# A change to a kernel

A Trainium2 kernel in raw Bass. Each change is traced through the code before it is run; then its result is given, and at the end why.

## The inputs

From the reference program:

~~~python
D_MODEL = 1024
BATCH = 1
SEQ = 256
DEPTH = 1
DEC_BATCH = 1
DEC_SEQ = 1024
PAST_LEN = 256
GRID_W = 64
EPS = 1e-6
D_HY = 512
HY_SHORT = 3
N_BANDS = 8
FILT_EMB = 1 + 2 * N_BANDS
FILT_HID = 64
DECAY_SLOW = -math.log(1e-2) / 1.5
DECAY_FAST = -math.log(1e-2) / 0.3
D_FN = 512
N_FN_GROUPS = 4
FN_GROUP = D_FN // N_FN_GROUPS
D_RG = 1024
N_RG_BLOCKS = 8
RG_BLOCK = D_RG // N_RG_BLOCKS
RG_CONV = 4
RG_C = 8.0
D_FF = -(-8 * D_MODEL // (3 * 256)) * 256
D_IN = 3 * D_HY + D_FN + 2 * D_RG + 3 * D_MODEL
SPLITS = (3 * D_HY, 3 * D_HY + D_FN, 3 * D_HY + D_FN + D_RG, 3 * D_HY + D_FN + 2 * D_RG)
kernel_name = 'hybrid_hyena_fnet_rglru_prefix_step'
_drawn_inputs = setup_inputs
def setup_inputs(seed: int = 0) -> dict:
    key = jax.random.key(seed)
    ks = iter(jax.random.split(key, 48))
    def nrm(shape, scale):
        return jax.random.normal(next(ks), shape, jnp.float32) * scale
    D = D_MODEL
    lam_u = jax.random.uniform(next(ks), (DEPTH, 2, D_RG), jnp.float32, 0.9, 0.999)
    return {
        'x_prompt': nrm((BATCH, SEQ, D), 1.0),
        'x_sample': nrm((DEC_BATCH, DEC_SEQ, D), 1.0),
        'c': nrm((DEC_BATCH, D), 1.0),
        'state_rglru': nrm((DEC_BATCH, DEPTH, 2, D_RG), 0.5),
        'c_ctx': nrm((D,), 1.0),
        'norm1_g': 1.0 + nrm((DEPTH, D), 0.02),
        'norm2_g': 1.0 + nrm((DEPTH, D), 0.02),
        'w_ada': nrm((DEPTH, D, 6 * D), 0.5 * D ** -0.5),
        'b_ada': nrm((DEPTH, 6 * D), 0.01),
        'w_in': nrm((DEPTH, D, D_IN), D ** -0.5),
        'hy_conv_w': nrm((DEPTH, HY_SHORT, 3 * D_HY), HY_SHORT ** -0.5),
        'hy_conv_b': nrm((DEPTH, 3 * D_HY), 0.01),
        'hy_f_w1': nrm((DEPTH, FILT_EMB, FILT_HID), FILT_EMB ** -0.5),
        'hy_f_b1': nrm((DEPTH, FILT_HID), 0.1),
        'hy_f_w2': nrm((DEPTH, FILT_HID, FILT_HID), FILT_HID ** -0.5),
        'hy_f_b2': nrm((DEPTH, FILT_HID), 0.1),
        'hy_f_w3': nrm((DEPTH, FILT_HID, 4 * D_HY), FILT_HID ** -0.5),
        'hy_f_freq': 1.0 + nrm((DEPTH, FILT_HID), 0.1),
        'hy_bias': nrm((DEPTH, 2, D_HY), 0.1),
        'w_a': nrm((DEPTH, D_HY, D), D_HY ** -0.5),
        'w_b': nrm((DEPTH, D_FN, D), D_FN ** -0.5),
        'rg_conv_w': nrm((DEPTH, RG_CONV, D_RG), RG_CONV ** -0.5),
        'rg_conv_b': nrm((DEPTH, D_RG), 0.01),
        'rg_wr': nrm((DEPTH, 2, N_RG_BLOCKS, RG_BLOCK, RG_BLOCK), RG_BLOCK ** -0.5),
        'rg_br': nrm((DEPTH, 2, D_RG), 0.01),
        'rg_wi': nrm((DEPTH, 2, N_RG_BLOCKS, RG_BLOCK, RG_BLOCK), RG_BLOCK ** -0.5),
        'rg_bi': nrm((DEPTH, 2, D_RG), 0.01),
        'rg_lam': jnp.log(lam_u) - jnp.log1p(-lam_u),
        'w_c': nrm((DEPTH, D_RG, D), D_RG ** -0.5),
        'w_o': nrm((DEPTH, D, D), D ** -0.5),
        'w_gu': nrm((DEPTH, D, 2 * D_FF), D ** -0.5),
        'w_down': nrm((DEPTH, D_FF, D), D_FF ** -0.5),
        'final_g': 1.0 + nrm((D,), 0.02),
    }
def setup_inputs(seed=0):
    import zlib
    import numpy as np
    out = dict(_drawn_inputs(seed))
    spreads = {}
    factors = {'state_rglru': 8.0,
     'norm1_g': 3.687,
     'norm2_g': 8.0,
     'rg_br': 29.325,
     'rg_bi': 26.166,
     'final_g': 7.554,
     'rg_conv_b': 6.258}
    for name, (base, spread) in spreads.items():
        noise = np.random.default_rng([zlib.crc32(name.encode()), seed]).standard_normal(out[name].shape)
        drawn = base * np.exp(spread * noise) if base else spread * noise
        out[name] = __import__('jax').numpy.asarray(drawn.astype(out[name].dtype))
    for name, factor in factors.items():
        out[name] = (out[name] * factor).astype(out[name].dtype)
    return out
~~~

## The kernel

This version passes the check below. Parts that the changes do not touch are left out, as marked.

~~~python
import math
from contextlib import ExitStack
import numpy as np
import concourse.bass as bass
from concourse import mybir
F32 = mybir.dt.float32
F32R = mybir.dt.float32r
ALU = mybir.AluOpType
ACT = mybir.ActivationFunctionType
AX_X = mybir.AxisListType.X
P = 128
D = 1024
KD = D // P
LAT, CTX = 1024, 256
T = LAT + CTX
NL, NC = LAT // P, CTX // P
NT = NL + NC
PIECES = [(0, 512, 0), (512, 1024, 0), (1024, 1280, 1)]
SEQS = [(0, LAT, 0), (LAT, T, 1)]
D_HY = 512
CH = D_HY // P
# ... lines 22 to 24 left out
RG_C = 8.0
FILT_EMB, FILT_HID = 17, 64
FH = 9 + 3
# ... lines 28 to 30 left out
ROWS_FIRST = ADA_FIRST // 2
QUAD, QUADS = 32, 4
FIRST_MIX = 3
MIX_BANKS = 5
V_N1, V_N2, V_FG, V_BADA = 0, KD, 2 * KD, 3 * KD
V_HY = V_BADA + 48
V_LAM = V_HY + 64
V_HB = V_LAM + 2 * KD
V_SEL = V_HB + 8
V_ALL = V_SEL + 2
R_CONV, R_CONVB, R_BR, R_BI, R_ST = 512, 516, 517, 519, 521
R_ALL = 523
TILES_L1, TILES_L2, TILES_L3 = 16, 16, 24
TILES_A, TILES_C, TILES_O = 4, 8, 8
L2_TILE0 = TILES_L1
# ... lines 46 to 51 stand in the diff
TWO_PI = [6.28125, 0.0019353071795864769]
ROUND = 1.5 * 2.0 ** 23
PI_BELOW = 3.1415925
SCRATCH = [("hy_s", (16, P, T)), ("k_s", (8, P, 2 * FH * P)), ("gate_s", (24, P, T)), ("za_s", (CH, P, T)),
# ... lines 56 to 133 left out
        for out, terms, first in ((w[i], terms_w, None), (x[i], terms_x, temp(12 + s))):
            sums.append((out, [(a, c) for a, c in terms if abs(c) > 1e-9], first))
    for k in range(4):
        for out, terms, first in sums:
# ... lines 138 to 151 left out
        self.eng, self.sem, self.n = eng, sem, 0
# ... lines 153 to 197 left out
def places(buf, width, first=0):
# ... lines 199 to 214 left out
        part = 0 if "re" in name else 1
# ... lines 216 to 228 left out
def build_program(nc, dr):
    ctx = ExitStack()
    with ctx:
        def sem(name):
            return ctx.enter_context(nc.semaphore(name))
        def sb(stack, name, shape, dt=F32):
            return stack.enter_context(nc.sbuf_tensor(name, shape, dt))
# ... lines 236 to 238 left out
        st = ExitStack()
# ... lines 240 to 244 left out
        h_hi = sb(ctx, "h_hi", [P, KD, T], F32R)
        h_lo = sb(ctx, "h_lo", [P, KD, T], F32R)
        vec = sb(ctx, "vec", [P, V_ALL])
        mod = sb(ctx, "mod", [P, 48, 2])
        norm_a = sb(ctx, "norm_a", [P, KD, 2])
        fin = sb(ctx, "fin", [P, KD, 2])
        ones = sb(ctx, "ones", [P, P])
        eps = sb(ctx, "eps", [P, 1])
# ... lines 253 to 256 left out
        sp_w = sb(ctx, "sp_w", [P, 6, 2 * KD])
        sp_pos = sb(ctx, "sp_pos", [P, 2 * KD])
        sp_neg = sb(ctx, "sp_neg", [P, 2 * KD])
        cvec = sb(ctx, "cvec", [P, KD, 2])
        csilu = sb(ctx, "csilu", [P, KD, QUAD])
        banks = ctx.enter_context(nc.psum_tensor("ps", [P, 8 * 512], F32))
        ps = [banks[:, 512 * b:512 * b + 512] for b in range(8)]
# ... lines 264 to 271 left out
        st = ExitStack()
        x_in = sb(st, "x_in", [P, KD, T])
        x_sq_sum = sb(st, "x_sq_sum", [P, T])
        x_sq = [sb(st, f"x_sq{s}", [P, T]) for s in range(2)]
        f_bias = sb(st, "f_bias", [P, 2])
        u_t = [sb(st, f"u_t{s}", [P, 512]) for s in range(2)]
        rstd_col = sb(st, "rstd_col", [P, 2 * NT])
# ... lines 279 to 283 left out
        st = ExitStack()
# ... lines 285 to 295 left out
        st = ExitStack()
# ... lines 297 to 306 left out
        st = ExitStack()
# ... lines 308 to 315 left out
        st = ExitStack()
# ... lines 317 to 328 left out
        st.close()
        low_stack = ExitStack()
        z2_hi = sb(low_stack, "z2_hi", [P, 4, T], F32R)
        z2_lo = sb(low_stack, "z2_lo", [P, 4, T], F32R)
# ... lines 333 to 340 stand in the diff
            return side[k % 2][:, a:e]
        st = ExitStack()
        act_hi = sb(st, "act_hi", [P, 2, T], F32R)
        act_lo = sb(st, "act_lo", [P, 2, T], F32R)
        st.close()
        low_stack.close()
# ... lines 347 to 352 stand in the diff
        sq_end = sil
        sq_end_sum = [w_raw[0][:, 0:512], w_raw[0][:, 512:1024], w_raw[1][:, 0:256]]
        vec_in, consts_in, cvec_in = sem("vec_in"), sem("consts_in"), sem("cvec_in")
# ... lines 356 to 364 left out
        side_in = [sem(f"side_in{s}") for s in range(2)]
# ... lines 366 to 370 left out
        split_done = sem("split_done")
        proj_done = [sem(f"proj_done{b}") for b in range(3)]
        proj_free = [sem(f"proj_free{b}") for b in range(3)]
        mix_done = [sem(f"mix_done{b}") for b in range(MIX_BANKS)]
        mix_free = [sem(f"mix_free{b}") for b in range(MIX_BANKS)]
# ... lines 376 to 383 left out
        sp_ready = sem("sp_ready")
        sp_e, sp_l = sem("sp_e"), sem("sp_l")
        sq_ready = sem("sq_ready")
        x_sq_summed = sem("x_sq_summed")
# ... lines 388 to 393 stand in the diff
        ss_ready = sem("ss_ready")
# ... lines 395 to 403 left out
        z_ready = sem("z_ready")
# ... lines 405 to 410 stand in the diff
        f_free = [sem(f"f_free{b}") for b in range(8)]
# ... lines 412 to 415 left out
        FILT_UNIT = (0, 1, 2, 4, 5, 6)
        SQUARES_UNIT = 3
        ROW_UNIT = tuple(range(7, 7 + 2 * ROWS_FIRST, 2))
        TURN_UNIT = tuple(range(8, 8 + 2 * ROWS_FIRST, 2))
        u_setup = MixUnits([0] * MIX_BANKS, 6 + 1 + 2 * ROWS_FIRST)
# ... lines 421 to 426 left out
        out_base = u3.after(CH)
        NORM_BANKS = (1, 2, 3)
        def mix(b):
            return ps[FIRST_MIX + b]
# ... lines 431 to 440 left out
        def _(sp):
            def load_tile(t, slot):
                sp.dma_start(w_raw[slot][:], stream[t]).then_inc(raw_in[slot], 16)
            def load_ahead(t, slot):
                sp.wait_ge(split_done, t + 1)
                load_tile(t + 2, slot)
# ... lines 447 to 528 left out
            def l3_pass(c, last):
                t = 6 * c + L3_TILE0
                for order in range(2):
# ... lines 532 to 537 left out
                    for g in range(3):
# ... lines 539 to 543 left out
                        sp.dma_start(dr["gate_s"][6 * c + j], g_st[:]).then_inc(gate_stored, 16)
# ... lines 545 to 550 left out
            with sp.Fori(0, CH - 1) as c:
                l3_pass(c, False)
            l3_pass(CH - 1, True)
            load_z(3, dr["zb_s"][3])
# ... lines 555 to 561 stand in the diff
                    sp.wait_ge(side_used, n - 9)
                sp.dma_start(side[n % 2][:], src).then_inc(side_in[n % 2], 16)
# ... lines 564 to 570 stand in the diff
                if n % 2:
                    load_ahead(OUT_TILE0 + (n - 5) // 2, (n - 5) // 2 % 2)
            for n in range(12, 16):
                load_z(n, z_src[n])
            for n in range(8):
                load_side(8 + n, gate_src[8 + n])
                load_ahead(OUT_TILE0 + 4 + n, n % 2)
            for n in range(8):
# ... lines 579 to 587 stand in the diff
            for p, (a, e, _) in enumerate(PIECES):
                sp.wait_ge(y_out, KD * (p + 1))
                sp.dma_start(dr["y"][:, :, a:e], x1[:, :, a:e]).then_inc(y_stored, 16)
# ... lines 591 to 593 left out
        def _(pool):
            nc.gpsimd.memset(csilu[:, :, 2:QUAD], 0.0).then_inc(csilu_set, 1)
            nc.gpsimd.memset(ones[:], 1.0).then_inc(consts_set, 1)
            nc.gpsimd.memset(eps[:], EPS).then_inc(consts_set, 1)
# ... lines 598 to 601 left out
            def split(t, slot, hi, lo):
                pool.wait_ge(raw_in[slot % 2], t * 8 + (16 - 8 * (slot % 2)))
                nc.gpsimd.tensor_tensor(hi[:], w_raw[slot % 2][:], zero_col[:].to_broadcast([P, D]),
                                        ALU.add).then_inc(pool_step, 1)
                pool.wait_ge(pool_step, t + 1)
                nc.gpsimd.tensor_tensor(lo[:], w_raw[slot % 2][:], hi[:].bitcast(F32),
                                        ALU.subtract).then_inc(split_done, 1)
            split(0, 0, w_hi[0], w_lo[0])
            split(1, 1, w_hi[1], w_lo[1])
            with pool.Fori(1, OUT_TILE0 // 2 + 1) as m:
# ... lines 612 to 625 stand in the diff
                         (f_done[7], 6 * s), (f_done[7], 6 * s)]
                for q in range(FFN_TILES):
                    pool.wait_ge(*frees[q])
                    split(FFN_TILES * s + (MIX_TILES + q), q, wf_hi[q], wf_lo[q])
        @block.tensor
        def _(pe):
            mm = nc.tensor.matmul
            def split_product(out, w_pair, x_pair, first, last):
                mm(out, w_pair[0], x_pair[0], start=first, stop=False)
                mm(out, w_pair[0], x_pair[1], start=False, stop=False)
                return mm(out, w_pair[1], x_pair[0], start=False, stop=last)
# ... lines 637 to 651 left out
            def mix_unit(units, it, j):
                b = units.bank(j)
                pe.wait_ge(mix_free[b], units.nth(it, j))
                return mix(b), mix_done[b]
# ... lines 656 to 664 left out
            def ada_turn_unit(units, it, j, rows, at, width):
                out, done = mix_unit(units, it, j)
                pe.wait_ge(ada_row_ready, rows)
                for q in range(width // P):
                    ins = mm(out[:, 2 * q:2 * q + 2], ada_row[:, at + q * P:at + (q + 1) * P],
                             vec[:, V_SEL:V_SEL + 2], start=True, stop=True)
                ins.then_inc(done, 1)
            pe.wait_ge(filt1_in, 32)
            for j, (a, e, _) in enumerate(PIECES):
                out, done = mix_unit(u_setup, 0, FILT_UNIT[j])
                mm(out[0:FILT_HID, 0:e - a], f_w1[:, :], feats[:, a:e], start=True, stop=True).then_inc(done, 1)
            pe.wait_ge(consts_set, 3)
            pe.wait_ge(filt_in, 32)
            pe.wait_ge(sin_ready, 1)
# ... lines 679 to 696 stand in the diff
                           rstd_diag[:, a // P:e // P, :].rearrange("p t m -> p (t m)"),
                           start=True, stop=True).then_inc(proj_done[b], 1)
            def fwd_unit(units, it, j, qs, imag, a_buf, mats):
                out, done = mix_unit(units, it, j)
                for s, q in enumerate(qs):
# ... lines 702 to 842 left out
            def wide_tile(t, use, slot):
                pe.wait_ge(split_done, t + 1)
                projection(use, [(w_hi[slot], w_lo[slot])] * KD, h_pairs,
                           [slice(k * P, k * P + P) for k in range(KD)])
            pe.wait_ge(z_split, 4)
            narrow_tiles(OUT_TILE0, use0)
            pe.wait_ge(z_split, 12)
            with pe.Fori(0, 4) as m:
                for s in range(2):
# ... lines 852 to 870 stand in the diff
                            q = 2 * j + up
                            if p == 0:
                                pe.wait_ge(split_done, FFN_TILES * s + (MIX_TILES + q + 1))
                            n = 2 * (2 * p + j) + up
                            pe.wait_ge(f_free[n % 4], 3 * s + (n // 4 + 1))
                            for k in range(KD):
                                if j == 0 and up == 0:
                                    pe.wait_ge(h2_ready, KD * p + k + 1)
                                ins = split_product(ps[n % 4][:, 0:e - a],
# ... lines 880 to 885 stand in the diff
                    for m in range(KD):
# ... lines 887 to 889 left out
                        for j in range(2):
                            ins = split_product(ps[b][:, 0:e - a],
# ... lines 892 to 897 stand in the diff
                mm(ps[p][:, 0:e - a], ones[:], sq_end_sum[p], start=True, stop=True).then_inc(ms3_ready, 1)
        @block.scalar
        def _(act):
            own = Chain(act, act_step)
            fn = nc.scalar.activation
            def take_mix(units, it, j):
                b = units.bank(j)
                act.wait_ge(mix_done[b], units.nth(it, j) + 1)
                return mix(b), mix_free[b]
            def mix_taken(units, it, j):
                act.wait_ge(mix_free[units.bank(j)], units.nth(it, j) + 1)
# ... lines 909 to 913 left out
            def take_filter(layer):
# ... lines 915 to 918 left out
                for j, (a, e, _) in enumerate(PIECES):
                    src, free = take_mix(u_setup, 0, FILT_UNIT[3 * layer + j])
                    fn(arg[0:rows, a:e], src[0:rows, 0:e - a], ACT.Identity, bias=f_bias[0:rows, layer:layer + 1],
                       scale=f_vec[0:rows, 2:3]).then_inc(free, 1)
            for k in range(KD):
                act.wait_ge(x_loaded[k], 16)
                if k >= 3:
                    act.wait_ge(x_sq_summed, k - 2)
# ... lines 927 to 941 stand in the diff
                own(fn(ada_row[:, :], src[:, :], ACT.Copy))
# ... lines 943 to 948 stand in the diff
                a, e, seq = PIECES[p]
                for k in range(KD):
                    act.wait_ge(made, KD * p + k + 1)
                    fn(h_hi[:, k, a:e], u_at(k, a, e), ACT.Identity,
                       bias=mod[:, shift_chunk + k, seq:seq + 1]).then_inc(rounded, 1)
            act.wait_ge(norm_ready, 1)
# ... lines 955 to 970 stand in the diff
                act.wait_ge(proj_done[0], tile + 2)
                act.wait_ge(proj_done[1], tile + 2)
                fn(hout[s][:, 0:LAT], banks[:, 0:LAT], ACT.Identity, bias=vec[:, bass.ds(4 * tile + (V_HY + 3), 1)],
                   scale=vec[:, bass.ds(4 * tile + (V_HY + 1), 1)]).then_inc(hy_base, 1)
                act.wait_ge(vec_in, 16)
                act.wait_ge(proj_done[2], tile + 2)
                fn(hout[s][:, LAT:T], ps[2][:, 0:CTX], ACT.Identity, bias=vec[:, bass.ds(4 * tile + (V_HY + 3), 1)],
                   scale=vec[:, bass.ds(4 * tile + (V_HY + 1), 1)]).then_inc(hy_base, 1)
# ... lines 979 to 1107 left out
            for n in range(16):
                raw, loaded, count, _ = raw_z(n)
                act.wait_ge(loaded, count)
                if n == 12:
                    for b in range(3):
                        act.wait_ge(proj_done[b], use0 + 8)
                dst = h_hi[:, n - 4, :] if 4 <= n < 12 else z2_hi[:, n % 12, :]
                fn(dst, raw[:], ACT.Copy).then_inc(zhi_ready, 1)
            for b in range(3):
                act.wait_ge(proj_done[b], use0 + 16)
# ... lines 1118 to 1142 stand in the diff
                        act.wait_ge(f_done[b], 3 * s + (2 * n // 4 + 1))
                        if n >= 2 or not first:
                            pb, puse = up_bank((n - 2) % 6)
                            act.wait_ge(f_free[pb], 3 * s + (puse + 2 - (3 if n < 2 else 0)))
                        fn(sil[n % 2][:, 0:e - a], ps[b][:, 0:e - a], ACT.Silu).then_inc(f_free[b], 1)
                    if n >= 1:
                        q = n - 1
                        pb, puse = up_bank(q)
                        act.wait_ge(f_free[pb], 3 * s + (puse + 2))
                        a, e, _ = PIECES[q // 2]
                        if not first:
                            v = KD * (q // 2) + KD - 1
                            act.wait_ge(f_done[4 + v % 4], 6 * s + (v // 4 + 1 - 6))
                        fn(act_hi[:, q % 2, a:e], a32[q % 2][:, 0:e - a], ACT.Copy).then_inc(ahi_ready, 1)
# ... lines 1157 to 1175 left out
        def _(dve):
# ... lines 1177 to 1179 left out
            def take_mix(units, it, j):
                b = units.bank(j)
                dve.wait_ge(mix_done[b], units.nth(it, j) + 1)
                return mix(b), mix_free[b]
# ... lines 1184 to 1190 left out
            def sum_square(k):
                dve.wait_ge(sq_ready, k + 1)
                if k >= 2:
                    dve.wait_ge(x_sq_summed, k - 1)
                tt(x_sq_sum[:], x_sq_sum[:], x_sq[k % 2][:], ALU.add).then_inc(x_sq_summed, 1)
            def reduce_angle(layer):
                rows = P if layer else FILT_HID
                for j in range(3):
                    mix_taken(u_setup, 0, FILT_UNIT[3 * layer + j])
                x, n = arg[0:rows, :], turns[0:rows, :]
                own(ts(n, x, 1.0 / (2 * math.pi), ROUND, ALU.mult, ALU.add))
                own(ts(n, n, ROUND, None, ALU.subtract))
# ... lines 1203 to 1212 stand in the diff
            dve.wait_ge(ident_in, 16)
            tt(rstd_diag[:, :, :], ident[:, :].unsqueeze(1).to_broadcast([P, NT, P]),
               rstd_col[:, :].rearrange("p (t s) -> p t s", s=2)[:, :, 0:1].to_broadcast([P, NT, P]),
               ALU.mult).then_inc(diag_ready, 1)
            def ada_add(units, it, j, group, n):
                src, free = take_mix(units, it, j)
                tt(mod[:, bass.ds(2 * group, n), :], src[:, 0:2 * n].rearrange("p (a b) -> p a b", a=n),
                   vec[:, bass.ds(2 * group + V_BADA, n)].unsqueeze(2).to_broadcast([P, n, 2]),
# ... lines 1221 to 1254 stand in the diff
                    own.settle()
                    dve.sem_inc(proj_free[0], 1)
            def norm_scale(gain, scale_chunk):
                for s in range(2):
                    own(stt(norm_a[:, :, s], mod[:, scale_chunk:scale_chunk + KD, s], 1.0,
                            vec[:, gain:gain + KD], ALU.add, ALU.mult))
            def norm_piece(p, x, root, u_at, shift_chunk, made, rounded, ready):
                a, e, seq = PIECES[p]
                for k in range(KD + 1):
                    if k < KD:
                        if KD * p + k >= 2:
                            dve.wait_ge(ready, KD * p + k - 1)
                        stt(u_at(k, a, e), x[:, k, a:e], norm_a[:, k, seq:seq + 1], root, ALU.mult,
                            ALU.mult).then_inc(made, 1)
                    if k:
                        dve.wait_ge(rounded, KD * p + k)
                        stt(h_lo[:, k - 1, a:e], u_at(k - 1, a, e), mod[:, shift_chunk + k - 1, seq:seq + 1],
                            h_hi[:, k - 1, a:e].bitcast(F32), ALU.add, ALU.subtract).then_inc(ready, 1)
            norm_scale(V_N1, KD)
            dve.sem_inc(norm_ready, 1)
            for p, (a, e, seq) in enumerate(PIECES):
                for k in range(KD + 1):
                    n = KD * p + k
# ... lines 1278 to 1296 stand in the diff
                               ALU.subtract).then_inc(h_ready, 1)
                        else:
# ... lines 1299 to 1305 stand in the diff
                left = vec[:, bass.ds(4 * tile + V_HY, 1)]
                right = vec[:, bass.ds(4 * tile + (V_HY + 2), 1)]
                dve.wait_ge(hy_base, 2 * tile + 2)
                own.add(stt(h[:, 1:LAT], banks[:, 0:LAT - 1], left, h[:, 1:LAT], ALU.mult, ALU.add))
# ... lines 1310 to 1314 left out
                for b in range(3):
                    dve.sem_inc(proj_free[b], 1)
# ... lines 1317 to 1520 left out
            for m in range(KD):
                if m == 0:
                    dve.wait_ge(side_used, KD)
                take_branch(16 + m, m)
# ... lines 1525 to 1557 stand in the diff
                ub, un = (2 * n + 1) % 4, (2 * n + 1) // 4
# ... lines 1559 to 1564 left out
            def gated_remainder(s, n):
                a, e, _ = PIECES[n // 2]
                dve.wait_ge(ahi_ready, 6 * s + (n + 1))
                tt(act_lo[:, n % 2, a:e], a32[n % 2][:, 0:e - a], act_hi[:, n % 2, a:e].bitcast(F32),
                   ALU.subtract).then_inc(act_ready, 1)
            def add_square_end(p, k):
# ... lines 1571 to 1573 left out
                a, e, _ = PIECES[p]
                tt(sq_end_sum[p], sq_end_sum[p], sq_end[k % 2][:, 0:e - a], ALU.add).then_inc(sq3_summed, 1)
# ... lines 1576 to 1582 stand in the diff
                        gated_remainder(s, n - 1)
                dve.wait_ge(act_ready, 6 * s + 6)
                for p, (a, e, seq) in enumerate(PIECES):
                    for m in range(KD):
                        v = KD * p + m
                        b = 4 + v % 4
                        dve.wait_ge(f_done[b], 6 * s + (v // 4 + 1))
                        stt(x1[:, m, a:e], ps[b][:, 0:e - a], mod[:, 5 * KD + m, seq:seq + 1], x1[:, m, a:e],
                            ALU.mult, ALU.add).then_inc(f_free[b], 1)
                        if last and m >= 2:
                            add_square_end(p, m - 1)
                    if last:
                        add_square_end(p, KD - 1)
# ... lines 1596 to 1669 left out
    lam = np.asarray(rg_lam)[0].reshape(2, KD, P).transpose(2, 1, 0).reshape(P, 16)
# ... lines 1671 to 1673 left out
    vec = np.concatenate([columns(np.asarray(norm1_g)[0]), columns(np.asarray(norm2_g)[0]),
                          columns(np.asarray(final_g)), columns(np.asarray(b_ada)[0]), hy, lam,
                          np.asarray(hy_bias)[0].reshape(8, P).T, sel], axis=1)
# ... lines 1677 to 1706 left out
    dr = {k: nc.dram_tensor(f"in_{k}", v.shape, F32, kind="ExternalInput").ap() for k, v in arrays.items()}
    for name, shape in (("y", (P, KD, T)), ("state_out", (P, KD, 2))):
        dr[name] = nc.dram_tensor(f"out_{name}", shape, F32, kind="ExternalOutput").ap()
    for name, shape in SCRATCH:
        dr[name] = nc.dram_tensor(f"scratch_{name}", shape, F32).ap()
# ... lines 1712 to 1716 left out
~~~

## The check

Each version is built for the chip and then run in the instruction-level simulator with its race detector on. The run must end, and the outputs must be finite and agree with the reference within bounds. A version can fail by a data race, a semaphore race, a deadlock, NaN or inf, wrong values, a read of memory that it has not written, or a refusal by the build. The simulator fills memory that was never written with NaN and refuses most reads of bytes that still belong to an earlier tile. The race detector takes semaphore waits and drains, with what follows from them, as order. Queue order serves between TensorE's matmuls and transposes, except in the row-tile case below; on another engine it does not order a compute instruction's write after an earlier compute instruction's read, whatever the distance. It also counts as data races, when nothing orders them, two engines on one PSUM bank and 32-partition quadrant, reads included; two matmuls from different row tiles of one tiling mode into one bank and quadrant; and two Pool instructions in which different Q7 cores both read or both write the same 16 partitions, the cores being counted from each operand's start partition. A wait on an engine's compute instruction covers its earlier compute instructions. Most reads of SBUF or PSUM bytes last written under another tensor's name are refused, padding included.

## Change 1, to the kernel above

~~~diff
--- before.py
+++ after.py
@@ -46,6 +46,9 @@
 L3_TILE0 = L2_TILE0 + TILES_L2
 OUT_TILE0 = L3_TILE0 + TILES_L3
 MIX_TILES = OUT_TILE0 + 2 * TILES_A + TILES_C + TILES_O
+OUT_BANKS = 4
+OUT_ORDER = [list(range(KD)), list(range(KD)), list(range(1, KD)) + [0]]
+NORM_AT = [{2: (0,), 3: (1, 2), 4: (3, 4), 5: (5, 6), 6: (7, 8)}, {2: (0,), 4: (1,), 6: (2,), KD: (3, 4, 5, 6, 7, 8)}]
 FFN_STEPS = FF // 2
 FFN_TILES = 6
 N_TILES = MIX_TILES + FFN_STEPS * FFN_TILES
@@ -333,8 +336,10 @@
         x1 = sb(low_stack, "x1", [P, KD, T])
         st = ExitStack()
         side = [sb(st, f"side{s}", [P, T]) for s in range(2)]
-        sb(st, "under_g_st", [P, 1664])
+        wo_first = [sb(st, "wo_first0", [P, D], F32R)]
+        sb(st, "under_g_st", [P, 1664 - D])
         zraw = [sb(st, f"zraw{s}", [P, T]) for s in range(2)]
+        wo_first.append(sb(st, "wo_first1", [P, D], F32R))
         st.close()
         sq_o, sq_sum = zraw
         def norm2_u(k, a, e):
@@ -347,6 +352,11 @@
         st = ExitStack()
         wf_hi = list(w_hi) + [sb(st, f"wf_hi{s}", [P, D], F32R) for s in range(2, 6)]
         wf_lo = list(w_lo) + [sb(st, f"wf_lo{s}", [P, D], F32R) for s in range(2, 6)]
+        last = ExitStack()
+        wo_last = [sb(last, f"wo_last{s}", [P, D], F32R) for s in range(2)]
+        last.close()
+        wo_hi = [wo_first[0]] + wf_hi + [wo_last[0]]
+        wo_lo = [wo_first[1]] + wf_lo + [wo_last[1]]
         sil = [sb(st, f"sil{s}", [P, 512]) for s in range(2)]
         a32 = [sb(st, f"a32_{s}", [P, 512]) for s in range(2)]
         st.close()
@@ -388,6 +398,7 @@
         rms_ready, diag_ready, norm_ready = sem("rms_ready"), sem("diag_ready"), sem("norm_ready")
         f_bias_set = sem("f_bias_set")
         u_ready, hi_ready, h_ready = sem("u_ready"), sem("hi_ready"), sem("h_ready")
+        u_act = sem("u_act")
         rin_zero = sem("rin_zero")
         hy_base, hy_conved = sem("hy_base"), sem("hy_conved")
         taps_ready, taps_sq = sem("taps_ready"), sem("taps_sq")
@@ -405,6 +416,9 @@
         zhi_ready, z_split = sem("zhi_ready"), sem("z_split")
         side_used = sem("side_used")
         mhi_ready, m_split = sem("mhi_ready"), sem("m_split")
+        x_again = [sem(f"x_again{m}") for m in range(KD)]
+        o_done = [sem(f"o_done{b}") for b in range(OUT_BANKS)]
+        o_free = [sem(f"o_free{b}") for b in range(OUT_BANKS)]
         sq1_ready, sq_summed = sem("sq1_ready"), sem("sq_summed")
         u2_ready, h2_hi, h2_ready = sem("u2_ready"), sem("h2_hi"), sem("h2_ready")
         f_done = [sem(f"f_done{b}") for b in range(8)]
@@ -555,7 +569,7 @@
             sp.wait_ge(za_stored, 16 * (1 + CH))
             sp.wait_ge(gate_stored, 16 * (1 + TILES_L3))
             def load_side(n, src):
-                if 2 <= n < 10 or n >= 26:
+                if 2 <= n < 10:
                     for b in range(3):
                         sp.wait_ge(proj_free[b], OUT_TILE0 + n)
                 elif n >= 10:
@@ -564,7 +578,7 @@
             z_src = [dr["zb_s"][c] for c in range(4)] + [dr["zc_s"][n] for n in range(8)] + \
                     [dr["za_s"][c] for c in range(4)]
             gate_src = [dr["gate_s"][8 + m] for m in range(8)] + [dr["gate_s"][16 + m] for m in range(8)] + \
-                       [dr["gate_s"][m] for m in range(8)] + [dr["x"][m] for m in range(8)]
+                       [dr["gate_s"][m] for m in range(8)]
             for n in range(4, 12):
                 load_z(n, z_src[n])
                 load_side(n - 4, gate_src[n - 4])
@@ -579,9 +593,10 @@
                 load_side(16 + n, gate_src[16 + n])
                 if n % 2:
                     load_ahead(OUT_TILE0 + 12 + n // 2, n // 2 % 2)
-            for n in range(8):
-                load_side(24 + n, gate_src[24 + n])
-                load_ahead(OUT_TILE0 + 16 + n, n % 2)
+            for m in range(KD):
+                sp.wait_ge(m_split, m + 1)
+                sp.dma_start(x1[:, m, :], dr["x"][m]).then_inc(x_again[m], 16)
+                load_ahead(OUT_TILE0 + 16 + m, m % 2)
             with sp.Fori(0, FFN_STEPS * FFN_TILES // 2 - 1) as m:
                 load_ahead(2 * m + MIX_TILES, 0)
                 load_ahead(2 * m + (MIX_TILES + 1), 1)
@@ -612,14 +627,18 @@
                 for s in range(2):
                     pool.wait_ge(proj_done[2], 2 * m + s)
                     split(2 * m + s, s, w_hi[s], w_lo[s])
-            chunks = [2] * TILES_A + [1] * TILES_C + [2] * TILES_A + [1] * TILES_O
+            chunks = [2] * TILES_A + [1] * TILES_C + [2] * TILES_A
             for n in range(2, len(chunks)):
                 t = OUT_TILE0 + n
                 pool.wait_ge(proj_done[2], OUT_TILE0 + 1 + sum(chunks[:n - 1]))
                 split(t, n % 2, w_hi[n % 2], w_lo[n % 2])
+            for m in range(TILES_O):
+                if m in (1, 2):
+                    pool.wait_ge(proj_done[2], OUT_TILE0 + 1 + sum(chunks[:len(chunks) - 2 + m]))
+                split(OUT_TILE0 + len(chunks) + m, m, wo_hi[m], wo_lo[m])
             for q in range(FFN_TILES):
-                if q < 2:
-                    pool.wait_ge(proj_done[2], OUT_TILE0 + 1 + 31 + q)
+                v = 2 * KD + OUT_ORDER[2].index(q + 1)
+                pool.wait_ge(o_done[v % OUT_BANKS], v // OUT_BANKS + 1)
                 split(MIX_TILES + q, q, wf_hi[q], wf_lo[q])
             with pool.Fori(1, FFN_STEPS) as s:
                 frees = [(f_done[0], 3 * s), (f_done[1], 3 * s), (f_done[2], 3 * s), (f_done[3], 3 * s),
@@ -679,18 +698,19 @@
             for j, (a, e, _) in enumerate(PIECES):
                 out, done = mix_unit(u_setup, 0, FILT_UNIT[3 + j])
                 mm(out[:, 0:e - a], f_w2[:, :], h1f[:, a:e], start=True, stop=True).then_inc(done, 1)
-            out, done = mix_unit(u_setup, 0, SQUARES_UNIT)
-            pe.wait_ge(x_sq_summed, KD - 1)
-            for tile in range(NT):
-                ins = mm(out[:, 2 * tile:2 * tile + 2], x_sq_sum[:, tile * P:(tile + 1) * P], ones[:, 0:2],
-                         start=True, stop=True)
-            ins.then_inc(done, 1)
             pe.wait_ge(csilu_set, 2)
             pe.wait_ge(vec_in, 16)
             for r in range(ROWS_FIRST):
                 ada_row_unit(u_setup, 0, ROW_UNIT[r], [2 * r, 2 * r + 1], 16)
+                if r == 0:
+                    out, done = mix_unit(u_setup, 0, SQUARES_UNIT)
+                    pe.wait_ge(x_sq_summed, KD - 1)
+                    for tile in range(NT):
+                        ins = mm(out[:, 2 * tile:2 * tile + 2], x_sq_sum[:, tile * P:(tile + 1) * P], ones[:, 0:2],
+                                 start=True, stop=True)
+                    ins.then_inc(done, 1)
                 ada_turn_unit(u_setup, 0, TURN_UNIT[r], r + 1, 0, 512)
-                if r == 0:
+                if r == 1:
                     pe.wait_ge(diag_ready, 1)
                     for b, (a, e, _) in enumerate(PIECES):
                         mm(ps[b][:, 0:e - a], ones[:],
@@ -852,19 +872,37 @@
                     wide_tile(2 * m + (OUT_TILE0 + 4 + s), 2 * m + (use0 + 8 + s), s)
             pe.wait_ge(z_split, 16)
             narrow_tiles(OUT_TILE0 + 12, use0 + 16)
-            pe.wait_ge(m_split, KD)
-            for m in range(KD):
-                wide_tile(OUT_TILE0 + 16 + m, use0 + 24 + m, m % 2)
-            for p, (a, e, _) in enumerate(PIECES):
+            def norm2_sum(p):
+                a, e, _ = PIECES[p]
                 b = NORM_BANKS[p]
                 pe.wait_ge(mix_free[b], out_base[b])
-                pe.wait_ge(sq_summed, 3 * (KD - 2) + p + 1)
+                pe.wait_ge(sq_summed, (KD - 1) * (p + 1))
                 mm(mix(b)[:, 0:e - a], ones[:], sq_sum[:, a:e], start=True, stop=True).then_inc(mix_done[b], 1)
-            for b in range(3):
-                pe.wait_ge(proj_free[b], use0 + 32)
-            for b in (0, 4):
-                pe.wait_ge(mix_free[b], out_base[b])
-            with pe.Fori(0, FFN_STEPS) as s:
+            for p, (a, e, _) in enumerate(PIECES):
+                for i, m in enumerate(OUT_ORDER[p]):
+                    v = KD * p + i
+                    b = v % OUT_BANKS
+                    if p == 0:
+                        pe.wait_ge(split_done, OUT_TILE0 + 16 + m + 1)
+                    if v < 3:
+                        pe.wait_ge(proj_free[v], use0 + 24)
+                    elif v == 3:
+                        pe.wait_ge(mix_free[0], out_base[0])
+                    else:
+                        pe.wait_ge(o_free[b], v // OUT_BANKS)
+                    for k in range(KD):
+                        if v == 0:
+                            pe.wait_ge(m_split, k + 1)
+                        ins = split_product(ps[b][:, 0:e - a],
+                                            [w[m][:, k * P:(k + 1) * P] for w in (wo_hi, wo_lo)],
+                                            [h_hi[:, k, a:e], h_lo[:, k, a:e]], k == 0, k == KD - 1)
+                    ins.then_inc(o_done[b], 1)
+                    if p and i == 1:
+                        norm2_sum(p - 1)
+            for b in range(OUT_BANKS):
+                pe.wait_ge(o_free[b], 3 * KD // OUT_BANKS)
+            pe.wait_ge(mix_free[4], out_base[4])
+            def ffn_step(s, first=False):
                 for p, (a, e, _) in enumerate(PIECES):
                     for j in range(2):
                         for up in range(2):
@@ -880,6 +918,8 @@
                                                     [wf_hi[q][:, k * P:(k + 1) * P], wf_lo[q][:, k * P:(k + 1) * P]],
                                                     [h_hi[:, k, a:e], h_lo[:, k, a:e]], k == 0, k == KD - 1)
                             ins.then_inc(f_done[n % 4], 1)
+                            if first and n == 0:
+                                norm2_sum(2)
                 pe.wait_ge(split_done, FFN_TILES * s + (MIX_TILES + FFN_TILES))
                 for p, (a, e, _) in enumerate(PIECES):
                     pe.wait_ge(act_ready, 6 * s + (2 * p + 2))
@@ -892,6 +932,9 @@
                                                 [w[4 + j][:, m * P:(m + 1) * P] for w in (wf_hi, wf_lo)],
                                                 [act_hi[:, j, a:e], act_lo[:, j, a:e]], j == 0, j == 1)
                         ins.then_inc(f_done[b], 1)
+            ffn_step(0, first=True)
+            with pe.Fori(1, FFN_STEPS) as s:
+                ffn_step(s)
             for p, (a, e, _) in enumerate(PIECES):
                 pe.wait_ge(f_free[p], 1 + 3 * FFN_STEPS)
                 pe.wait_ge(sq3_summed, (KD - 1) * (p + 1))
@@ -927,15 +970,16 @@
                 fn((x_sq[k % 2] if k else x_sq_sum)[:], x_in[:, k, :], ACT.Square).then_inc(sq_ready, 1)
                 if k == 1:
                     take_filter(0)
+                if k == 3:
+                    act.wait_ge(sp_ready, 1)
+                    fn(sp_w[:, 2, :], sp_w[:, 1, :], ACT.Exp).then_inc(sp_e, 1)
+                    act.wait_ge(sp_ready, 2)
+                    fn(sp_w[:, 4, :], sp_w[:, 3, :], ACT.Ln).then_inc(sp_l, 1)
                 if k == KD - 3:
                     act.wait_ge(arg_ready, 1)
                     fn(h1f[:, :], arg[0:FILT_HID, :], ACT.Sin).then_inc(sin_ready, 1)
             take_filter(1)
             act.wait_ge(consts_set, 3)
-            src, free = take_mix(u_setup, 0, SQUARES_UNIT)
-            own(fn(rstd_col[:, :], src[:, 0:2 * NT], ACT.Sqrt, bias=eps[:, 0:1], scale=1.0 / D))
-            act.sem_inc(free, 1)
-            act.sem_inc(rms_ready, 1)
             for r in range(ROWS_FIRST):
                 src, free = take_mix(u_setup, 0, ROW_UNIT[r])
                 act.wait_ge(mod_ready, r)
@@ -943,6 +987,11 @@
                 act.sem_inc(free, 1)
                 act.sem_inc(ada_row_ready, 1)
                 if r == 0:
+                    src, free = take_mix(u_setup, 0, SQUARES_UNIT)
+                    own(fn(rstd_col[:, :], src[:, 0:2 * NT], ACT.Sqrt, bias=eps[:, 0:1], scale=1.0 / D))
+                    act.sem_inc(free, 1)
+                    act.sem_inc(rms_ready, 1)
+                if r == 1:
                     act.wait_ge(arg_ready, 2)
                     fn(h2f[:, :], arg[:, :], ACT.Sin).then_inc(sin_ready, 1)
             def round_normed(p, u_at, shift_chunk, made, rounded):
@@ -955,16 +1004,17 @@
             for p, (a, e, seq) in enumerate(PIECES):
                 for k in range(KD):
                     if p == 0:
+                        if k % 2:
+                            if k >= 2:
+                                act.wait_ge(h_ready, k - 1)
+                            fn(u_t[k % 2][:, 0:e - a], x_in[:, k, a:e], ACT.Identity, bias=mod[:, k, seq:seq + 1],
+                               scale=norm_a[:, k, seq:seq + 1]).then_inc(u_act, 1)
                         fn(h_hi[:, k, a:e], x_in[:, k, a:e], ACT.Identity, bias=mod[:, k, seq:seq + 1],
                            scale=norm_a[:, k, seq:seq + 1]).then_inc(hi_ready, 1)
                     else:
-                        act.wait_ge(u_ready, KD * p + k + 1)
+                        act.wait_ge(u_ready, KD * p + k + 1 - KD // 2)
                         fn(h_hi[:, k, a:e], u_t[(KD * p + k) % 2][:, 0:e - a], ACT.Identity,
                            bias=mod[:, k, seq:seq + 1]).then_inc(hi_ready, 1)
-            act.wait_ge(sp_ready, 1)
-            fn(sp_w[:, 2, :], sp_w[:, 1, :], ACT.Exp).then_inc(sp_e, 1)
-            act.wait_ge(sp_ready, 2)
-            fn(sp_w[:, 4, :], sp_w[:, 3, :], ACT.Ln).then_inc(sp_l, 1)
             own.restart()
             def conv_base(tile, s):
                 act.wait_ge(hy_stored[s], 8 * tile + (16 - 8 * s))
@@ -1118,25 +1168,40 @@
             for m in range(KD):
                 act.wait_ge(side_used, KD + m + 1)
                 fn(h_hi[:, m, :], x1[:, m, :], ACT.Copy).then_inc(mhi_ready, 1)
-            for k in range(KD):
-                for b, (a, e, _) in enumerate(PIECES):
-                    act.wait_ge(proj_free[b], use0 + 24 + k + 1)
-                    if k >= 2:
-                        act.wait_ge(sq_summed, 3 * (k - 2) + b + 1)
-                    fn((sq_o if k else sq_sum)[:, a:e], x1[:, k, a:e], ACT.Square).then_inc(sq1_ready, 1)
-            for p, (a, e, _) in enumerate(PIECES):
+            def norm2_root(p):
+                a, e, _ = PIECES[p]
                 b = NORM_BANKS[p]
                 act.wait_ge(mix_done[b], out_base[b] + 1)
                 fn(mix(b)[:, 0:e - a], mix(b)[:, 0:e - a], ACT.Sqrt, bias=eps[:, 0:1],
                    scale=1.0 / D).then_inc(mix_free[b], 1)
-            for p in range(2):
-                round_normed(p, norm2_u, 3 * KD, u2_ready, h2_hi)
+            def norm2_round(p, k):
+                a, e, seq = PIECES[p]
+                act.wait_ge(u2_ready, KD * p + k + 1)
+                fn(h_hi[:, k, a:e], norm2_u(k, a, e), ACT.Identity,
+                   bias=mod[:, 3 * KD + k, seq:seq + 1]).then_inc(h2_hi, 1)
+            for p, (a, e, _) in enumerate(PIECES):
+                for i in range(KD + 1):
+                    if i < KD:
+                        v = KD * p + i
+                        act.wait_ge(o_free[v % OUT_BANKS], v // OUT_BANKS + 1)
+                        if i >= 2:
+                            act.wait_ge(sq_summed, (KD - 1) * p + i - 1)
+                        fn((sq_o if i else sq_sum)[:, a:e], x1[:, OUT_ORDER[p][i], a:e],
+                           ACT.Square).then_inc(sq1_ready, 1)
+                    if p:
+                        if i == 2:
+                            norm2_root(p - 1)
+                        for k in NORM_AT[p - 1].get(i, ()):
+                            if k < KD:
+                                norm2_round(p - 1, k)
+            norm2_root(2)
             def up_bank(n):
                 return (2 * n + 1) % 4, (2 * n + 1) // 4
             def ffn_step(s, first):
                 for n in range(7):
                     if first and n == 2:
-                        round_normed(2, norm2_u, 3 * KD, u2_ready, h2_hi)
+                        for k in range(KD):
+                            norm2_round(2, k)
                     if n < 6:
                         a, e, _ = PIECES[n // 2]
                         b = 2 * n % 4
@@ -1203,10 +1268,39 @@
                 for part in TWO_PI:
                     own(stt(x, n, -part, x, ALU.mult, ALU.add))
                 ts(x, x, PI_BELOW, -PI_BELOW, ALU.min, ALU.max).then_inc(arg_ready, 1)
+            def softplus(part):
+                w = [sp_w[:, n, :] for n in range(6)]
+                if part == 0:
+                    dve.wait_ge(vec_in, 16)
+                    lam = vec[:, V_LAM:V_LAM + 16]
+                    own(ts(w[0], lam, -1.0, None, ALU.mult))
+                    own(tt(w[1], lam, w[0], ALU.min))
+                    own(ts(w[0], w[0], 0.0, None, ALU.max))
+                    dve.sem_inc(sp_ready, 1)
+                if part == 1:
+                    dve.wait_ge(sp_e, 1)
+                    own(ts(w[3], w[2], 1.0, None, ALU.add))
+                    dve.sem_inc(sp_ready, 1)
+                    own(ts(w[5], w[3], 1.0, None, ALU.subtract))
+                    own(ts(sp_pos[:], w[5], 0.0, None, ALU.is_equal))
+                    own(tt(w[5], w[5], sp_pos[:], ALU.add))
+                    own(nc.vector.reciprocal(w[5], w[5]))
+                if part == 2:
+                    dve.wait_ge(sp_l, 1)
+                    own(tt(w[4], w[4], sp_pos[:], ALU.add))
+                    own(tt(w[4], w[4], w[5], ALU.mult))
+                    own(tt(w[4], w[4], w[2], ALU.mult))
+                    own(tt(w[4], w[4], w[0], ALU.add))
+                    own(ts(sp_pos[:], w[4], RG_C, None, ALU.mult))
+                    own(ts(sp_neg[:], w[4], -RG_C, None, ALU.mult))
             sum_square(1)
+            softplus(0)
             reduce_angle(0)
+            softplus(1)
             for k in range(2, KD):
                 sum_square(k)
+                if k == 4:
+                    softplus(2)
             reduce_angle(1)
             dve.wait_ge(rms_ready, 1)
             own(nc.vector.reciprocal(rstd_col[:, :], rstd_col[:, :]))
@@ -1221,34 +1315,12 @@
                    ALU.add).then_inc(free, 1)
                 dve.wait_ge(free, units.nth(it, j) + 1)
                 dve.sem_inc(mod_ready, 1)
-            def softplus():
-                dve.wait_ge(vec_in, 16)
-                lam = vec[:, V_LAM:V_LAM + 16]
-                w = [sp_w[:, n, :] for n in range(6)]
-                own(ts(w[0], lam, -1.0, None, ALU.mult))
-                own(tt(w[1], lam, w[0], ALU.min))
-                own(ts(w[0], w[0], 0.0, None, ALU.max))
-                dve.sem_inc(sp_ready, 1)
-                dve.wait_ge(sp_e, 1)
-                own(ts(w[3], w[2], 1.0, None, ALU.add))
-                dve.sem_inc(sp_ready, 1)
-                own(ts(w[5], w[3], 1.0, None, ALU.subtract))
-                own(ts(sp_pos[:], w[5], 0.0, None, ALU.is_equal))
-                own(tt(w[5], w[5], sp_pos[:], ALU.add))
-                own(nc.vector.reciprocal(w[5], w[5]))
-                dve.wait_ge(sp_l, 1)
-                own(tt(w[4], w[4], sp_pos[:], ALU.add))
-                own(tt(w[4], w[4], w[5], ALU.mult))
-                own(tt(w[4], w[4], w[2], ALU.mult))
-                own(tt(w[4], w[4], w[0], ALU.add))
-                own(ts(sp_pos[:], w[4], RG_C, None, ALU.mult))
-                own(ts(sp_neg[:], w[4], -RG_C, None, ALU.mult))
             dve.wait_ge(vec_in, 16)
             for r in range(ROWS_FIRST):
                 ada_add(u_setup, 0, TURN_UNIT[r], 2 * r, 4)
-                if r == 0:
+                if r == 1:
                     dve.wait_ge(proj_done[0], 1)
-                for k in ((0, 1, 2), (3, 4, 5), (6, 7), ())[r]:
+                for k in ((), (0, 1, 2, 3), (4, 5, 6, 7), ())[r]:
                     dve.wait_ge(x_loaded[k], 16)
                     own.add(tt(x_in[:, k, 0:512], x_in[:, k, 0:512], ps[0], ALU.mult))
                 if r == 2:
@@ -1278,19 +1350,24 @@
                     if k < KD:
                         if n >= 2:
                             dve.wait_ge(h_ready, n - 1)
-                        if p == 0:
+                        if p == 0 and k % 2 == 0:
                             ts(u_t[n % 2][:, 0:e - a], x_in[:, k, a:e], norm_a[:, k, seq:seq + 1],
                                mod[:, k, seq:seq + 1], ALU.mult, ALU.add).then_inc(u_ready, 1)
-                        else:
+                        elif p:
                             if k == 0:
                                 dve.wait_ge(proj_done[p], 1)
                             stt(u_t[n % 2][:, 0:e - a], x_in[:, k, a:e], norm_a[:, k, seq:seq + 1], ps[p][:, 0:e - a],
                                 ALU.mult, ALU.mult).then_inc(u_ready, 1)
                             if k == KD - 1:
-                                dve.wait_ge(u_ready, n + 1)
+                                dve.wait_ge(u_ready, n + 1 - KD // 2)
                                 dve.sem_inc(proj_free[p], 1)
                     if k:
-                        dve.wait_ge(u_ready, n)
+                        if p:
+                            dve.wait_ge(u_ready, n - KD // 2)
+                        elif k % 2:
+                            dve.wait_ge(u_ready, k // 2 + 1)
+                        else:
+                            dve.wait_ge(u_act, k // 2)
                         dve.wait_ge(hi_ready, n)
                         if p == 0:
                             tt(h_lo[:, k - 1, a:e], u_t[(n - 1) % 2][:, 0:e - a], h_hi[:, k - 1, a:e].bitcast(F32),
@@ -1299,7 +1376,6 @@
                             stt(h_lo[:, k - 1, a:e], u_t[(n - 1) % 2][:, 0:e - a], mod[:, k - 1, seq:seq + 1],
                                 h_hi[:, k - 1, a:e].bitcast(F32), ALU.add, ALU.subtract).then_inc(h_ready, 1)
             dve.wait_ge(h_ready, 3 * KD)
-            softplus()
             own.restart()
             def conv_sides(tile, s):
                 h = hout[s]
@@ -1525,33 +1601,48 @@
                 if m:
                     split_merged(m - 1)
             split_merged(KD - 1)
-            dve.wait_ge(m_split, KD)
-            def add_square(k, b):
-                a, e, _ = PIECES[b]
-                dve.wait_ge(sq1_ready, 3 * k + b + 1)
-                if k >= 2:
-                    dve.wait_ge(sq_summed, 3 * (k - 2) + b + 1)
+            norm_scale(V_N2, 4 * KD)
+            def add_square(p, i):
+                a, e, _ = PIECES[p]
+                dve.wait_ge(sq1_ready, KD * p + i + 1)
+                if i >= 2:
+                    dve.wait_ge(sq_summed, (KD - 1) * p + i - 1)
                 tt(sq_sum[:, a:e], sq_sum[:, a:e], sq_o[:, a:e], ALU.add).then_inc(sq_summed, 1)
-            for m in range(KD):
-                job = 24 + m
-                dve.wait_ge(side_in[job % 2], 16 * (job // 2 + 1))
-                for b, (a, e, seq) in enumerate(PIECES):
-                    dve.wait_ge(proj_done[b], use0 + job + 1)
-                    stt(x1[:, m, a:e], ps[b][:, 0:e - a], mod[:, 2 * KD + m, seq:seq + 1], side[job % 2][:, a:e],
-                        ALU.mult, ALU.add).then_inc(proj_free[b], 1)
-                    if m >= 2:
-                        add_square(m - 1, b)
-            for b in range(3):
-                add_square(KD - 1, b)
-            norm_scale(V_N2, 4 * KD)
-            def norm2_piece(p):
+            def norm2_root(p):
                 a, e, _ = PIECES[p]
                 b = NORM_BANKS[p]
                 dve.wait_ge(mix_free[b], out_base[b] + 1)
                 own(nc.vector.reciprocal(mix(b)[:, 0:e - a], mix(b)[:, 0:e - a]))
-                norm_piece(p, x1, mix(b)[:, 0:e - a], norm2_u, 3 * KD, u2_ready, h2_hi, h2_ready)
-            norm2_piece(0)
-            norm2_piece(1)
+            def norm2_part(p, k):
+                a, e, seq = PIECES[p]
+                if k < KD:
+                    if KD * p + k >= 2:
+                        dve.wait_ge(h2_ready, KD * p + k - 1)
+                    stt(norm2_u(k, a, e), x1[:, k, a:e], norm_a[:, k, seq:seq + 1],
+                        mix(NORM_BANKS[p])[:, 0:e - a], ALU.mult, ALU.mult).then_inc(u2_ready, 1)
+                if k:
+                    dve.wait_ge(h2_hi, KD * p + k)
+                    stt(h_lo[:, k - 1, a:e], norm2_u(k - 1, a, e), mod[:, 3 * KD + k - 1, seq:seq + 1],
+                        h_hi[:, k - 1, a:e].bitcast(F32), ALU.add, ALU.subtract).then_inc(h2_ready, 1)
+            for p, (a, e, seq) in enumerate(PIECES):
+                for i in range(KD + 1):
+                    if i < KD:
+                        m = OUT_ORDER[p][i]
+                        v = KD * p + i
+                        b = v % OUT_BANKS
+                        dve.wait_ge(x_again[m], 16)
+                        dve.wait_ge(o_done[b], v // OUT_BANKS + 1)
+                        stt(x1[:, m, a:e], ps[b][:, 0:e - a], mod[:, 2 * KD + m, seq:seq + 1], x1[:, m, a:e],
+                            ALU.mult, ALU.add).then_inc(o_free[b], 1)
+                        if i >= 2:
+                            add_square(p, i - 1)
+                        if i == KD - 1:
+                            add_square(p, i)
+                    if p:
+                        if i == 2:
+                            norm2_root(p - 1)
+                        for k in NORM_AT[p - 1].get(i, ()):
+                            norm2_part(p - 1, k)
             def gated_unit(s, n):
                 a, e, _ = PIECES[n // 2]
                 gb, gn = 2 * n % 4, 2 * n // 4
@@ -1576,7 +1667,9 @@
             def ffn_step(s, first=False, last=False):
                 for n in range(7):
                     if first and n == 2:
-                        norm2_piece(2)
+                        norm2_root(2)
+                        for k in range(KD + 1):
+                            norm2_part(2, k)
                     if n < 6:
                         gated_unit(s, n)
                     if n:
~~~

### Trace

1. Hunks in order.
- Constants: `OUT_BANKS`, `OUT_ORDER`, `NORM_AT`.
- SBUF: `wo_first0` (inside the old `under_g_st` space), `wo_first1`, `wo_last0/1` (closed before `sil`, `a32`), lists `wo_hi`, `wo_lo`.
- Semaphores: `u_act`, `x_again[8]`, `o_done[4]`, `o_free[4]`.
- SP: x is loaded into `x1` after `m_split`, no longer into `side`.
- Pool: W_O splits into `wo_*`; FFN splits wait on `o_done`.
- PE: squares unit after row 0; rstd broadcast at r==1; W_O piece by piece on ps[0..3]; `norm2_sum`; first FFN step peeled.
- ACT: softplus Exp/Ln at k==3; rstd Sqrt at r==0; Sin at r==1; odd `u_t` writes; norm2 interleaved.
- DVE: softplus in three early parts; x scaling at r=1,2; `u_ready` counts; norm2 interleaved.

2. Softplus order. DVE: `sum_square(1)`, `softplus(0)`, `reduce_angle(0)`, `softplus(1)`. ACT at k==3 first waits `x_sq_summed` 1, given by `sum_square(1)`, then `sp_ready` 1 and 2. `reduce_angle(0)` needs `take_filter(0)`, issued at k==1. `softplus(1)` needs only `sp_e`, so `sp_ready` 2 arrives. `sum_square(4)` needs ACT's k=4 square, which needs `x_sq_summed` 2. No cycle. `own` is left out; the chain is the same text as before.

3. Mix units. `bank(j)` and `nth` are left out. If bank is j%5: squares j=3 is bank 3 use 0, TURN[0]=8 is bank 3 use 1, ROW[0]=7 is bank 2 use 1. PE order is row 0, squares, turn 0; ACT order is row 0, squares. Bank 3's free comes from the squares Sqrt, before turn 0 needs it. `diag_ready` comes ahead of DVE's ada loop and needs only `rms_ready`. DVE waits `proj_done[0]` 1 at r==1 after turn 1, and PE issues the broadcast right after turn 1. The tuple still covers k 0..7 before the r==2 settle.

4. The new ACT write of `u_t[1]`. It runs at k=1,3,5,7 with `act.wait_ge(h_ready, k - 1)` for k≥3. The previous reader is the h_lo for k-2, which is increment k-1. Covered. At k=1 there is no earlier printed user. DVE reads `u_t[(k-1)%2]`: k=1 waits `u_ready` 1 (ts k=0), k=2 waits `u_act` 1, k=8 waits `u_act` 4. Piece 0 gives `u_ready` 4, so p=1,k=0 (n=8) is count 5 = n+1-4, matching ACT's `KD*p+k+1-KD//2`. The DVE write at n=9 into `u_t[1]` waits `h_ready` 8, whose producer waited `u_act` 4 and `hi_ready` 8. Both `norm_a` and `mod` sit behind `norm_ready`. Closed.

5. `x1` reload. SP waits `m_split` m+1 before overwriting `x1[:, m]`. `split_merged` is left out; the ACT copy of `x1[:, m]` feeds `mhi_ready`. Whether the split waits on it is not printed. DVE waits `x_again[m]` 16, one semaphore per DMA. `load_ahead(OUT_TILE0+16+m)` waits `split_done` of W_O tile m. That split needs `raw_in` (a load SP issued two `load_ahead` calls earlier), `proj_done[2]` and Pool's own `pool_step`, never the completion of the `x1` DMA, so there is no cycle.

6. Pool waits. `chunks` has 16 entries, sum 24. For m=1, `wo_hi[1]` is `w_hi[0]`, last read by tile 14: `sum(chunks[:15])`=22, the form the n-loop gives for n=16. For m=2 (`w_hi[1]`, tile 15) the sum is 24. Both hold. `split` uses `slot % 2`, parity matches t=72+m. FFN tile q overwrites `wo[q+1]`, whose index in `OUT_ORDER[2]` is q, so v=16+q: q=0 waits `o_done[0]` 5, q=5 waits `o_done[1]` 6. Matmuls complete in program order (the Trainium skill, "TensorE: Matmul & The Clock Gate"), so earlier pieces are covered.

7. Unwaited splits m=0 and m=3..7. Pool writes m=0 after split n=15, which waited `proj_done[2]` OUT_TILE0+1+20. Layout after `x1`, in floats: side0 0–1280, side1 1280–2560, `wo_first0` 2560–3584, pad to 4224, zraw0 4224–5504, zraw1 5504–6784, `wo_first1` 6784–7808. `act_hi/lo` span 0–5120. Line 347 follows `low_stack.close()`, so `wf_hi2..5`, `wf_lo2..5`, `wo_last` start where `z2_hi` did: z2 is 10240 floats, the ten buffers are 8192+2048=10240. They end exactly at `x1`. Is z2 still read? Its last reader is the narrow tiles 12..15; m=3 follows the m=2 wait for sum 24, in Pool program order. Covered. Users of the bytes under `wo_first0/1` in the L3 phase are left out; the chain through `proj_done` lies well after them.

8. `wo_last` aliases `sil` and `a32`. In piece 2 m=7 is not last: v=22. The first Silu waits `f_done[0]`, a later matmul. Covered; `a32` follows. `wo_first0` overlaps `act_*`, last read at v=23; `act_hi` is written after `f_free`/`f_done` of FFN matmuls. `norm2_u` (side) and `sq_o`, `sq_sum` (zraw) keep their places; the `act_hi` write at n=1, columns 0–512, lands on side0 columns 0–512, last read in piece 0's norm2, ordered through `h2_ready` 8 and `f_done`.

9. W_O banks. v<3 waits `proj_free[v]` use0+24, v=3 waits `mix_free[0]` (ps[3]), v≥4 waits `o_free[b]` v//4. Norm banks are ps[4..6], disjoint. Each `o_*` reaches 6, matching `3*KD//OUT_BANKS`. `sq_summed` gives 7 per piece. ACT square i≥2 waits 7p+i-1, the add of i-1, which read `sq_o`. DVE `add_square(p,i)` waits `sq1_ready` 8p+i+1 and the preceding add. The first `sq_sum` write over zraw follows PE's `z_split` 16 through `o_done`.

10. Deadlock test. `norm2_sum(p-1)` follows v=8p+1 and needs adds from piece p-1 only. ACT root at i==2 follows square i=2, which needs DVE stt i=2 and add 1, both ahead of DVE's root wait. Round k needs part k; DVE part k+1 needs round k; both use `NORM_AT` at the same i, with square i needing only DVE stt i and add i-1, issued before the parts. `NORM_AT[0]` and `[1]` each list 0..8 in order. No cycle.

11. `h_hi` overwrite. Rounds of piece p-1 write its columns; the last PE reader is v=8p-1, covered by ACT's `o_free` wait for v=8p+2. DVE's `h_lo` write follows `h2_hi`. The removed `dve.wait_ge(m_split, KD)` is replaced by `x_again[m]` and PE's per-k `m_split` wait at v==0. `norm_scale` moves earlier and writes `norm_a`, unread since norm1.

12. FFN peel. `norm2_sum(2)` follows n=0. ACT `norm2_root(2)` stands before its FFN step and needs n=0's matmuls, which need `h2_ready` ≤8, split q=0 and `f_free[0]` 1 (initial grant left out). DVE's n==2 root waits that Sqrt. Down matmuls on ps[4..6] need `act_ready` 2p+2, yet ps[6] is first written at p=0, m=2: DVE issues remainder 1 (count 2) at n=2, after all `norm2_part(2,k)`; a wait on it covers the earlier DVE reads of mix(3). The dropped `mix_free[0]` wait now sits at v==3.

13. Weighing. No printed count disagrees and no cycle was found. Growth is `wo_first1`, 4 KiB, ending 7808 floats past `x1`; the total cannot be formed. The riskiest new access is Pool's write of `wo_last` and `wf_*[2..5]` over z2, closed by the m=2 `proj_done[2]` wait; next is `wo_first0/1` over unseen earlier tensors. The forecast is a pass.

Verdict before the run: it passes the check (chance of passing: 72 in 100).

### Result

The version passed the check.

## Why change 1 passed

A near version failed with a data race:

~~~text
RaceCondition: Single-core race (core 0)
READ(u_t0) without proper synchronization with prior op WRITE(u_t0) which is DVE instruction #49, but this READ is only synchronized with DVE instructions through #48.
Prior Instruction I-6287 : DVE TensorScalarPtr out=[dt.float32@u_t0_set:[[512, 128], [1, 512]]] in=[dt.float32@x_in_set:[[10240, 128], [1, 512]], dt.float32@norm_a_set:[[16, 128], [1, 1]], dt.float32@mod_set:[[96, 128], [1, 1]]] op0=AluOpType.mult reverse0=False op1=AluOpType.add reverse1=False apply_transpose=False is_tensor_scalar_addr=False is_scalar_tensor_tensor=False is_tensor_tensor_scan=False negate_second_output=False  update:S[u_ready]++1
[cut]
~~~

From that version to this one:

~~~diff
--- before.py
+++ after.py
@@ -1013,5 +1013,5 @@
                            scale=norm_a[:, k, seq:seq + 1]).then_inc(hi_ready, 1)
                     else:
-                        act.wait_ge(u_ready, KD * p + k + 1)
+                        act.wait_ge(u_ready, KD * p + k + 1 - KD // 2)
                         fn(h_hi[:, k, a:e], u_t[(KD * p + k) % 2][:, 0:e - a], ACT.Identity,
                            bias=mod[:, k, seq:seq + 1]).then_inc(hi_ready, 1)
@@ -1351,10 +1351,8 @@
                         if n >= 2:
                             dve.wait_ge(h_ready, n - 1)
-                        if p == 0 and k % 2:
-                            dve.sem_inc(u_ready, 1)
-                        elif p == 0:
+                        if p == 0 and k % 2 == 0:
                             ts(u_t[n % 2][:, 0:e - a], x_in[:, k, a:e], norm_a[:, k, seq:seq + 1],
                                mod[:, k, seq:seq + 1], ALU.mult, ALU.add).then_inc(u_ready, 1)
-                        else:
+                        elif p:
                             if k == 0:
                                 dve.wait_ge(proj_done[p], 1)
@@ -1362,9 +1360,12 @@
                                 ALU.mult, ALU.mult).then_inc(u_ready, 1)
                             if k == KD - 1:
-                                dve.wait_ge(u_ready, n + 1)
+                                dve.wait_ge(u_ready, n + 1 - KD // 2)
                                 dve.sem_inc(proj_free[p], 1)
                     if k:
-                        dve.wait_ge(u_ready, n)
-                        if p == 0:
+                        if p:
+                            dve.wait_ge(u_ready, n - KD // 2)
+                        elif k % 2:
+                            dve.wait_ge(u_ready, k // 2 + 1)
+                        else:
                             dve.wait_ge(u_act, k // 2)
                         dve.wait_ge(hi_ready, n)
~~~

The tightest place is the norm1 hand-off through `u_t`. ACT now writes `u_t[1]` for odd k of piece 0, so DVE writes only even k and `u_ready` must count real writes. With `if p == 0 and k % 2 == 0:` every increment hangs on a `ts` or `stt` by `then_inc`: 4 in piece 0, then n+1-4. The read of `u_t[0]` at k=1 waits `dve.wait_ge(u_ready, k // 2 + 1)`, and only the `ts` of k=0 can supply that 1.

The near version kept the old counts with a filler `dve.sem_inc(u_ready, 1)` at odd k, ahead of `dve.wait_ge(u_ready, n)`. At k=1 the filler alone gives 1 while the `ts` of k=0 may still be writing `u_t0`. The message names a piece-0 `ts` write (TensorScalarPtr into `u_t0`, DVE #49), without its k; the reader is cut, likely the `tt` into `h_lo`. Before the change the same wait was safe because every count came from a `ts` or `stt` by `then_inc`.

The rule is from the skill: "PSUM — Partial Sum Buffer" says an increment signals completion when attached to the producing engine instruction or to a drain, not to a trailing sequencer instruction, and "VectorE: DVE Perf Modes" says a same-engine read-after-write without a semaphore can read stale data on trn2. The message agrees. The pass is a simulator result; a chip run is not run.

The trace in hindsight. The forecast was right. Step 4 decided it: `u_ready` reaches 4 in piece 0, k=1 waits 1, n=8 is count 5; all recount, though it never said that each increment is attached to a write. Step 7's layout is right: "pad to 4224, zraw0 4224–5504, zraw1 5504–6784, `wo_first1` 6784–7808". 1664 − 1024 = 640 and 3584 + 640 = 4224 holds. Step 3 is false in one word: `diag_ready` does not need "only `rms_ready`", since its `tt` also follows `dve.wait_ge(ident_in, 16)`; the order it argues for is not changed by this. Step 3 rested on a guess of `bank(j)`; steps 2, 5, 7 and 12 on left-out lines (`own`, `split_merged`, earlier users under `wo_first0/1`, the first `f_free` grant). The pass settles the space doubt, and these for the simulator only.

To carry over. When a change moves some writes of a double-buffered tile to another engine, recount the old semaphore from its attached `then_inc` calls, and count a bare `sem_inc` only behind a wait or drain that covers the write. A bare `sem_inc` added to keep the old counts can satisfy a wait before the write it was meant to cover has finished.
